# A change to a kernel

A Trainium2 kernel in raw Bass. Each change is traced through the code before it is run; then its result is given, and at the end why.

## The inputs

From the reference program:

~~~python
D_MODEL = 1024
BATCH = 1
SEQ = 256
DEPTH = 1
MEM_LEN = 256
ATT_HEADS = 8
ATT_HEAD_DIM = 64
ATT_WIDTH = ATT_HEADS * ATT_HEAD_DIM
MOBA_BLOCK = 256
MOBA_TOPK = 3
QUERY_CHUNK = 32
REL_BUCKETS = 32
REL_MAX_DIST = 128
CONV_WIDTH = D_MODEL // 2
CONV_K = 3
XATT_HEADS = 4
XATT_HEAD_DIM = 128
XATT_WIDTH = XATT_HEADS * XATT_HEAD_DIM
N_BRANCH = 3
N_EXPERTS = 32
TOP_K = 4
D_EXPERT = D_MODEL
SWIGLU_LIMIT = 7.0
SWIGLU_ALPHA = 1.702
ROUTE_BLOCK = 128
EPS = 1e-5
NEG = -1e30
IN_COLS = 3 * ATT_WIDTH + 3 * CONV_WIDTH + XATT_WIDTH + N_BRANCH * D_MODEL
kernel_name = "hybrid_moba_shortconv_xattn_moe"
_drawn_inputs = setup_inputs
def setup_inputs(seed: int = 0) -> dict:
    key = jax.random.key(seed)
    ks = jax.random.split(key, 24)
    f32 = jnp.float32
    L = DEPTH
    def nrm(k, shape, fan_in):
        return jax.random.normal(k, shape, f32) * (fan_in ** -0.5)
    def gain(k, shape):
        return 1.0 + 0.05 * jax.random.normal(k, shape, f32)
    return {
        "x": jax.random.normal(ks[0], (BATCH, SEQ, D_MODEL), f32),
        "mem": jax.random.normal(ks[1], (BATCH, MEM_LEN, D_MODEL), f32),
        "rel_bias": 0.3 * jax.random.normal(ks[2], (REL_BUCKETS, ATT_HEADS), f32),
        "norm_mix_g": gain(ks[3], (L, D_MODEL)),
        "w_in": nrm(ks[4], (L, D_MODEL, IN_COLS), D_MODEL),
        "b_gate": 0.1 * jax.random.normal(ks[5], (L, N_BRANCH, D_MODEL), f32),
        "conv_w": nrm(ks[6], (L, CONV_K, CONV_WIDTH), CONV_K),
        "norm_mem_g": gain(ks[7], (L, D_MODEL)),
        "w_mem_kv": nrm(ks[8], (L, D_MODEL, 2 * XATT_WIDTH), D_MODEL),
        "w_br_att": nrm(ks[9], (L, ATT_WIDTH, D_MODEL), ATT_WIDTH),
        "w_br_conv": nrm(ks[10], (L, CONV_WIDTH, D_MODEL), CONV_WIDTH),
        "w_br_xatt": nrm(ks[11], (L, XATT_WIDTH, D_MODEL), XATT_WIDTH),
        "w_out": nrm(ks[12], (L, D_MODEL, D_MODEL), D_MODEL),
        "norm_ffn_g": gain(ks[13], (L, D_MODEL)),
        "w_router": nrm(ks[14], (L, D_MODEL, N_EXPERTS), D_MODEL),
        "b_router": 0.01 * jax.random.normal(ks[15], (L, N_EXPERTS), f32),
        "w_gu": nrm(ks[16], (L, N_EXPERTS, D_MODEL, 2 * D_EXPERT), D_MODEL),
        "b_gu": 0.01 * jax.random.normal(ks[17], (L, N_EXPERTS, 2 * D_EXPERT), f32),
        "w_down": nrm(ks[18], (L, N_EXPERTS, D_EXPERT, D_MODEL), D_EXPERT),
        "b_down": 0.01 * jax.random.normal(ks[19], (L, N_EXPERTS, D_MODEL), f32),
        "norm_final_g": gain(ks[20], (D_MODEL,)),
    }
def setup_inputs(seed=0):
    import zlib
    import numpy as np
    out = dict(_drawn_inputs(seed))
    spreads = {}
    factors = {'norm_mem_g': 3.748, 'b_router': 3.136, 'b_gu': 8.0, 'b_down': 8.0}
    for name, (base, spread) in spreads.items():
        noise = np.random.default_rng([zlib.crc32(name.encode()), seed]).standard_normal(out[name].shape)
        drawn = base * np.exp(spread * noise) if base else spread * noise
        out[name] = __import__('jax').numpy.asarray(drawn.astype(out[name].dtype))
    for name, factor in factors.items():
        out[name] = (out[name] * factor).astype(out[name].dtype)
    return out
~~~

## The kernel

This version passes the check below. Parts that the changes do not touch are left out, as marked.

~~~python
import concourse.bass as bass
from concourse import mybir
import numpy as np
import math
from contextlib import ExitStack
P = 128
D = 1024
S = 256
M = 256
ATT_H, ATT_D = 8, 64
X_H, X_D = 4, 128
CONV = 512
E = 32
TOPK = 4
BUCKETS = 32
MAX_DIST = 128
EPS = 1e-5
NEG = -1e30
LIMIT = 7.0
ALPHA = 1.702
F = D
KC = D // P
TT = S // P
SLOTS = 64
PASSES = S // SLOTS
STEPS = PASSES * E
TOEP = 3 * P - 1
RING = 16
PIECE = 2048
DRING = 4
IN_ORDER = 4
QA, KA, VA, CB, CC, CU, QX, GL = 0, 512, 1024, 1536, 2048, 2560, 3072, 3584
PROJ = ([("w_mem_kv", 256 * j) for j in range(4)]
        + [("w_in", col + 256 * j) for col in (QA, KA, VA, CC, CU, QX, CB) for j in range(2)])
BRANCHES = [(1, "w_br_conv"), (0, "w_br_att"), (2, "w_br_xatt")]
GROUPS = [(b, w, half) for b, w in BRANCHES for half in range(2)]
N_PROJ = len(PROJ)
FIRST_HEAD = N_PROJ - ATT_H
N_MIX = N_PROJ + 3 * len(GROUPS) + 4
FIRST_CONV = PROJ.index(("w_in", CU))
HEADS = ATT_H + X_H
MIX_RING = 12
def merged_tile(n):
    return GROUPS[n // 2][2] * 4 + (n % 2) * 2
def mixer_slot(p):
    return (p + 8 - (N_MIX - MIX_RING)) % MIX_RING
def mixer_loads(p):
    return sum(mixer_slot(q) == mixer_slot(p) for q in range(p + 1))
def loads_before(slot):
    return sum(mixer_slot(q) == slot for q in range(N_MIX))
C_ID, C_TRI, C_SLOT, C_HALF, C_PICK = 0, P, 2 * P, 3 * P, 4 * P
C_KEPT = C_PICK + STEPS + 1
def shape_constants():
# ... lines 54 to 57 left out
    c[:, C_SLOT:C_SLOT + P] = np.tile(np.arange(SLOTS), 2)[None]
# ... lines 59 to 73 left out
def trunk_layer(nc, a, out, scratch):
    ctx = ExitStack()
    with ctx:
        build(nc, a, out, scratch, ctx)
def build(nc, a, out, scratch, ctx):
# ... lines 79 to 82 left out
    ALU = mybir.AluOpType
    ACT = mybir.ActivationFunctionType
    AX = mybir.AxisListType
    def sb(name, shape, dt=fp32):
        return nc.alloc_sbuf_tensor(name, shape, dt)
    at_of = {}
    def region(name, shape):
        tensor = sb(name, shape)
        at_of[name] = nc.sbuf_base - 4 * math.prod(shape[1:])
        return tensor
    def rounded(name, shape, where, at):
        return nc.alloc_sbuf_tensor_at(name, shape, fp32r, offset=at_of[where] + 4 * at)
    ring = region("ring", [P, RING, PIECE])
    dring = region("dring", [P, DRING, PIECE])
    region_x = region("region_x", [P, 2048])
    region_h = region("region_h", [P, 2048])
    region_r = region("region_r", [P, 6152])
# ... lines 100 to 105 left out
    mask = nc.alloc_sbuf_tensor_at("mask", [P, TT, E], mybir.dt.bfloat16,
                                   offset=at_of["region_r"] + 4 * 5384)
# ... lines 108 to 110 left out
    norm = sb("norm", [P, 4, 8])
    more_i32 = sb("more_i32", [1, 1], i32)
    best_u = sb("best_u", [P, TT, 8], u32)
    ident = consts[:, C_ID:C_ID + P]
    before = consts[:, C_TRI:C_TRI + P]
# ... lines 116 to 134 left out
    merged_low = rounded("merged_low", [P, KC, S], "dring", 3 * PIECE)
    merged_high = rounded("merged_high", [P, KC, S], "region_r", 0)
# ... lines 137 to 141 left out
    x2 = mem_nat
# ... lines 143 to 146 left out
    h2 = x_nat
# ... lines 148 to 168 left out
    hidT = region_r[:, 3072:3584]
    x2T = region_r[:, 0:2048].rearrange("p (c t) -> p c t", c=KC)
    logit_parts = region_r[:, 4096:4352]
    place = region_r[:, 4096:4096 + 2 * (STEPS + 1)].rearrange("p (t s) -> p t s", t=TT)
    wexp = region_r[:, 4354:4354 + 2 * (STEPS + 1)].rearrange("p (t s) -> p t s", t=TT)
    gat = region_r[:, 4612:4612 + TT * SLOTS].rearrange("p (t s) -> p t s", t=TT)
    sca = region_r[:, 4740:4740 + TT * P].rearrange("p (t s) -> p t s", t=TT)
    w_slot = region_r[:, 6132:6133]
    unused = region_r[:, 3584:3584 + TT * P]
    logit = region_r[:, 5316:5380].rearrange("p (t e) -> p t e", t=TT)
    best = region_r[:, 5476:5492].rearrange("p (t k) -> p t k", t=TT)
    best_i = region_r[:, 5492:5508].rearrange("p (t k) -> p t k", t=TT)
    elog = region_r[:, 4612:4676].rearrange("p (t e) -> p t e", t=TT)
    gain_out = ring[:, 8, 0:D]
    rank = region_r[:, 5508:5572].rearrange("p (t e) -> p t e", t=TT)
    small = region_r[:, 5572:5588]
    w_rt = region_r[:, 5588:5844].rearrange("p (c e) -> p c e", c=KC)
    b_rt = region_r[:, 5844:5876]
    wexpT = region_r[0:E, 5876:6132]
    bank = [nc.alloc_psum_tensor(f"bank{n}", [P, 512], fp32) for n in range(8)]
    acc = [bank[0:2], bank[2:4]]
    gate_ps, lin_ps, tr_ps, y_ps = bank[4], bank[5], bank[6], bank[7]
    def sem(name):
        return ctx.enter_context(nc.semaphore(name))
    x_in = [sem(f"x_in{t}") for t in range(TT)]
    mem_in = [sem(f"mem_in{t}") for t in range(TT)]
    table_in, flip_in, rows_in, bias_in, scratch_out = sem("table_in"), sem("flip_in"), sem("rows_in"), sem("bias_in"), sem("scratch_out")
    x_again_in, b_gu_in, b_down_in, router_in = sem("x_again_in"), sem("b_gu_in"), sem("b_down_in"), sem("router_in")
    final_gain_in, out_done = sem("final_gain_in"), sem("out_done")
    piece_in = [sem(f"piece_in{n}") for n in range(RING)]
    down_in = [sem(f"down_in{n}") for n in range(DRING)]
    pieces_used, downs_used = sem("pieces_used"), sem("downs_used")
    cols_done, dist_done, bias_flipped = sem("cols_done"), sem("dist_done"), sem("bias_flipped")
    hT_done, scores_done = sem("hT_done"), sem("scores_done")
    probsT_done, pv_done, branch_done = sem("probsT_done"), sem("pv_done"), sem("branch_done")
    x2T_done, logit_parts_done, logits_done, rank_done = sem("x2T_done"), sem("logit_parts_done"), sem("logits_done"), sem("rank_done")
    wexpT_done, acc_done = sem("wexpT_done"), sem("acc_done")
    gathered, scaT_done, hidT_done, scattered = sem("gathered"), sem("scaT_done"), sem("hidT_done"), sem("scattered")
    w_high_ready, w_low_ready = sem("w_high_ready"), sem("w_low_ready")
    gained, act_high, hT_parts = sem("gained"), sem("act_high"), sem("hT_parts")
    conv_high, conv_parts, y_att_high_ready = sem("conv_high"), sem("conv_parts"), sem("y_att_high_ready")
    merged_high_ready, merged_parts = sem("merged_high_ready"), sem("merged_parts")
    cols_sb, dist_sb, mean_done, normed = sem("cols_sb"), sem("dist_sb"), sem("mean_done"), sem("normed")
    bias_sb = sem("bias_sb")
    proj_sb, att_scores_read, top_ready = sem("proj_sb"), sem("att_scores_read"), sem("top_ready")
    probs_ready, merged_sb, x2_sb, h2_sb = sem("probs_ready"), sem("merged_sb"), sem("x2_sb"), sem("h2_sb")
    x2T_sb, logit_parts_sb, w_rt_ready, counting_ready = sem("x2T_sb"), sem("logit_parts_sb"), sem("w_rt_ready"), sem("counting_ready")
    best_ready, mask_sb, weights_sb, wexpT_sb = sem("best_ready"), sem("mask_sb"), sem("weights_sb"), sem("wexpT_sb")
    passes_ready = sem("passes_ready")
# ... lines 218 to 220 left out
    sum_ready, fin_sb, dve_step = sem("sum_ready"), sem("fin_sb"), sem("dve_step")
    x2T_copied = sem("x2T_copied")
    sq_done, root_done, exp_done, probsT_sb = sem("sq_done"), sem("root_done"), sem("exp_done"), sem("probsT_sb")
    y_att_sb, gates_sb, router_exp = sem("y_att_sb"), sem("gates_sb"), sem("router_exp")
# ... lines 225 to 227 left out
    def _(sp):
        def mixer_piece(p, src, chunks):
            if p >= MIX_RING:
                sp.wait_ge(pieces_used, p - MIX_RING + 1)
            q = mixer_slot(p)
            sp.dma_start(ring[:, q, :].rearrange("p (c n) -> p c n", c=chunks), src).then_inc(piece_in[q], 16)
        sp.dma_start(table_hot, a["table_hot"]).then_inc(table_in, 16)
        for t in range(TT):
            sp.dma_start(mem_nat[:, t, :], a["mem"][0, t * P:(t + 1) * P, :]).then_inc(mem_in[t], 16)
        sp.dma_start(rows, a["rows"]).then_inc(rows_in, 16)
        sp.dma_start(consts[:, :], a["consts"][:, 0:C_KEPT]).then_inc(rows_in, 16)
        p = 0
        for name, col in PROJ:
            if p == 1:
                for t in range(TT):
                    sp.dma_start(x_nat[:, t, :], a["x"][0, t * P:(t + 1) * P, :]).then_inc(x_in[t], 16)
                sp.dma_start(flip, a["consts"][:, C_KEPT:]).then_inc(flip_in, 16)
            if p == 3:
                sp.wait_ge(bias_in, 16)
            mixer_piece(p, a[name][0, :, col:col + 256].rearrange("(c p) n -> p c n", p=P), KC)
            p += 1
        for b, name, half in GROUPS:
            for j in range(2):
                col = GL + b * D + half * 512 + j * 256
                mixer_piece(p, a["w_in"][0, :, col:col + 256].rearrange("(c p) n -> p c n", p=P), KC)
                p += 1
            mixer_piece(p, a[name][0, :, half * 512:half * 512 + 512].rearrange("(c p) n -> p c n", p=P), 4)
            p += 1
        for j in range(4):
            mixer_piece(p, a["w_out"][0, j * 256:(j + 1) * 256, :].rearrange("(c p) n -> p c n", p=P), 2)
            p += 1
        sp.wait_ge(y_att_sb, ATT_H // 2 + X_H)
        sp.dma_start(x_again, a["x"][0].rearrange("(t p) d -> p t d", p=P)).then_inc(x_again_in, 16)
        def expert_up(expert, slot0, uses, chunks=range(KC)):
            for c in chunks:
                if uses is not None:
                    sp.wait_ge(pieces_used, uses + c)
                sp.dma_start(ring[:, slot0 + c, :],
                             a["w_gu"][0, bass.ds(expert, 1), c * P:(c + 1) * P, :].rearrange("e p n -> (e p) n"))\
                  .then_inc(piece_in[slot0 + c], 16)
        def expert_down(expert, uses):
            for j in range(DRING):
                if uses is not None:
                    sp.wait_ge(downs_used, uses + j)
                sp.dma_start(dring[:, j, :].rearrange("p (c n) -> p c n", c=2),
                             a["w_down"][0, bass.ds(expert, 1), j * 256:(j + 1) * 256, :]
                             .rearrange("e (c p) n -> p (e c) n", p=P)).then_inc(down_in[j], 16)
        expert_up(0, 8, N_MIX - MIX_RING + 1, range(MIX_RING - 8))
        expert_up(1, 0, N_MIX - 7)
        expert_up(0, 8, None, range(MIX_RING - 8, KC))
        expert_down(0, None)
        sp.wait_ge(passes_ready, 1)
        more = sp.value_load(more_i32[0:1, 0:1], min_val=0, max_val=PASSES - 1)
        with sp.Fori(0, more * (E // 2) + (E // 2 - 1 - IN_ORDER)) as i:
            expert_up((i * 2 + 2) % E, 8, i * 16 + (N_MIX - RING + 17))
            expert_down((i * 2 + 1) % E, i * 8 + 1)
            expert_up((i * 2 + 3) % E, 0, i * 16 + (N_MIX - RING + 25))
            expert_down((i * 2 + 2) % E, i * 8 + 5)
        ups, downs = more * (KC * E) + (N_MIX - RING + 1), more * (DRING * E) + (1 - DRING)
        e0 = E - 2 * IN_ORDER
        expert_down(e0 - 1, downs + DRING * (e0 - 1))
        with sp.Fori(0, IN_ORDER) as i:
            for u in range(2):
                e = i * 2 + (e0 + u)
                expert_up(e, 8 * (1 - u), ups + e * KC)
                expert_down(e, downs + e * DRING)
        sp.wait_ge(pieces_used, more * (KC * E) + (KC * (E - 1) + N_MIX))
        sp.dma_start(b_down, a["b_down"][0]).then_inc(b_down_in, 16)
        sp.dma_start(gain_out, a["norm_final_g"].unsqueeze(0).broadcast_to([P, D])).then_inc(final_gain_in, 16)
        for t in range(TT):
            sp.wait_ge(fin_sb, t + 1)
            sp.dma_start(out[0, t * P:(t + 1) * P, :], x2[:, t, :]).then_inc(out_done, 16)
        sp.wait_ge(out_done, 16 * TT)
    @block.gpsimd
    def _(pool):
# ... lines 303 to 307 left out
        pool.wait_ge(scratch_out, 16)
        pool.dma_start(bias, bass.AP(scratch.tensor, 0, [[1, P], [384, ATT_H], [1, 2 * P]])).then_inc(bias_in, 16)
        pool.wait_ge(conv_parts, 2)
        pool.dma_start(b_gu, a["b_gu"]).then_inc(b_gu_in, 16)
# ... lines 312 to 315 left out
    def _(act):
        act.wait_ge(mean_done, 1)
        act.activation(norm[:, 0, 4:6], norm[:, 0, 2:4], ACT.Sqrt)
        def square_sums(src, into, n, t):
            act.activation(into[:, t, :], src[:, t, :], ACT.Square, accum_out=norm[:, n, t:t + 1]).then_inc(sq_done, 1)
        def root(n):
            act.wait_ge(mean_done, n + 2)
            act.activation(norm[:, n, 4:6], norm[:, n, 2:4], ACT.Sqrt).then_inc(root_done, 1)
        def w_high_part(p):
            if p >= N_MIX:
                return
            q = mixer_slot(p)
            act.wait_ge(piece_in[q], 16 * mixer_loads(p))
            if p >= 3:
                act.wait_ge(pieces_used, p - 2)
            act.activation(w_high[p % 3][:, :], ring[:, q, :], ACT.Copy).then_inc(w_high_ready, 1)
        def act_high_part(u, src, dst):
            act.wait_ge(gained, u + 1)
            t, half = u % 4 // 2, u % 2
            cut = (slice(None), slice(4 * half, 4 * half + 4), slice(t * P, (t + 1) * P))
            act.activation(dst[cut], src[cut], ACT.Copy).then_inc(act_high, 1)
# ... lines 337 to 366 left out
        def probsT_copy(hh):
            act.wait_ge(probsT_done, hh + 1)
            n = 384 if hh < ATT_H else 512
            act.activation(probsT[hh % 2][:, 0:n], bank[4][:, 0:n], ACT.Copy).then_inc(probsT_sb, 1)
        def pv_high(hh):
            if hh < ATT_H and hh % 2 == 0:
                return
            u, dst = ((hh // 2, y_att_high[:, hh // 2, :]) if hh < ATT_H else
                      (hh - ATT_H // 2, y_x_high[:, hh - ATT_H, :]))
            act.wait_ge(pv_done, u + 1)
            act.activation(dst, bank[5][:, 0:256], ACT.Copy).then_inc(y_att_high_ready, 1)
        def heads(j):
            if 0 <= j - 2 < HEADS:
                probsT_copy(j - 2)
            if 0 <= j - 3 < HEADS:
                pv_high(j - 3)
            if 0 <= j < HEADS:
                exp(j)
        for p in range(N_PROJ):
# ... lines 386 to 389 left out
            if PROJ[p][0] == "w_in" and CB <= PROJ[p][1] < CC:
                k = (PROJ[p][1] - CB) // P
                act.wait_ge(proj_sb, p + 1)
                act.activation(y_conv_high[:, k:k + 2, :], y_conv[:, k:k + 2, :], ACT.Copy).then_inc(conv_high, 1)
            heads(p - FIRST_HEAD)
        def sigmoid(n):
            b, _, half = GROUPS[n // 2]
            act.wait_ge(pieces_used, N_PROJ + 3 * (n // 2) + n % 2 + 1)
            if n >= 2:
                act.wait_ge(merged_sb, n - 1)
            for k in range(2):
                tile = b * 8 + half * 4 + (n % 2) * 2 + k
                last = act.activation(sig[n % 2][:, k * 256:k * 256 + 256], bank[n % 2][:, k * 256:k * 256 + 256],
                                      ACT.Sigmoid, bias=b_gate[:, tile:tile + 1])
            last.then_inc(gates_sb, 1)
        def merged_high_part(n):
            if n < 8:
                return
            tile = merged_tile(n)
            act.wait_ge(merged_sb, n + 1)
            act.activation(merged_high[:, tile:tile + 2, :], merged[:, tile:tile + 2, :], ACT.Copy)\
                .then_inc(merged_high_ready, 1)
# ... lines 412 to 426 left out
            act.wait_ge(x2T_done, u + 1)
            act.activation(x2T[:, 4 * u:4 * u + 4, 0:P], bank[6 + u][:, :].rearrange("p (c t) -> p c t", c=4), ACT.Copy)\
                .then_inc(x2T_copied, 1)
        for t in range(TT):
            act.wait_ge(x2_sb, 2 * t + 2)
            act.wait_ge(sq_done, 2 * TT + t)
            square_sums(x2, squares2, 2, t)
        root(2)
        act.wait_ge(best_ready, 1)
        for t in range(TT):
            last = act.activation(elog[:, t, :], logit[:, t, :], ACT.Exp, bias=small[:, t:t + 1])
        last.then_inc(router_exp, 1)
        act.wait_ge(passes_ready, 1)
        more = act.value_load(more_i32[0:1, 0:1], min_val=0, max_val=PASSES - 1)
        with act.Fori(0, more * (E // 2) + E // 2) as i:
            for u in range(2):
                s = i * 2 + u
                act.wait_ge(g_ready, s + 1)
                act.activation(sg, g_sb, ACT.Sigmoid, scale=ALPHA).then_inc(sig_ready, 1)
                act.wait_ge(scaT_done, s + 1)
                act.wait_ge(y_ready, s + 1)
                act.activation(unused, y_ps[:, 0:TT * P], ACT.Copy, accum_out=w_slot).then_inc(w_slot_ready, 1)
                act.wait_ge(hidT_done, s + 1)
                act.activation(hidT, tr_ps[:, :], ACT.Copy).then_inc(hidT_sb, 1)
                act.wait_ge(downs_used, (s + 1) * DRING)
                act.wait_ge(w_slot_ready, s + 1)
                act.activation(y_parts[0:64, 0:512], y_ps[0:64, :], ACT.Copy, scale=w_slot[0:64, :])
# ... lines 454 to 456 left out
        for t in range(TT):
            act.wait_ge(sum_ready, t + 1)
            square_sums(x2, h2, 3, t)
            act.wait_ge(mean_done, 5 + t)
            act.activation(norm[:, 3, 4 + t:5 + t], norm[:, 3, 2 + t:3 + t], ACT.Sqrt).then_inc(root_done, 1)
    @block.vector
    def _(dve):
        steps = [0]
        def link(ins):
            steps[0] += 1
            ins.then_inc(dve_step, 1)
            dve.wait_ge(dve_step, steps[0])
        dve.memset(norm[:, 0, 2:4], 1.0).then_inc(mean_done, 1)
        dve.memset(counting[:, 1, :], 1.0)
        dve.memset(z[:, :, 0:2], 0.0)
        def rstd(n):
            dve.wait_ge(sq_done, TT * (n + 1))
            dve.tensor_scalar(norm[:, n, 2:4], norm[:, n, 0:2], 1.0 / D, EPS, ALU.mult, ALU.add).then_inc(mean_done, 1)
            dve.wait_ge(root_done, n + 1)
            link(dve.reciprocal(norm[:, n, 6:8], norm[:, n, 4:6]))
        def normalise(n, src, dst, done):
            for t in range(TT):
                dve.tensor_scalar(dst[:, t, :], src[:, t, :], norm[:, n, 6 + t:7 + t], None, ALU.mult).then_inc(done, 1)
        def with_gain(ps, gain, dst, half, t, done):
            g4 = gain[:, 4 * half:4 * half + 4].unsqueeze(2).broadcast_to([P, 4, P])
            dve.tensor_tensor(dst[:, 4 * half:4 * half + 4, t * P:(t + 1) * P],
                              ps[:, :].rearrange("p (c t) -> p c t", c=4), g4, ALU.mult).then_inc(done, 1)
        dve.wait_ge(dist_done, 1)
        dve.tensor_copy(bias_of_dist, bank[3][0:ATT_H, 0:TOEP]).then_inc(dist_sb, 1)
        dve.wait_ge(cols_done, 1)
        dve.tensor_copy(cols[:, :], bank[2][:, 0:60]).then_inc(cols_sb, 1)
        def act_low_parts(u0, src, high, low):
            for u in range(u0, u0 + 4):
                dve.wait_ge(act_high, u + 1)
                t, half = u % 4 // 2, u % 2
                cut = (slice(None), slice(4 * half, 4 * half + 4), slice(t * P, (t + 1) * P))
                dve.tensor_tensor(low[cut], src[cut], high[cut].bitcast(fp32), ALU.subtract).then_inc(hT_parts, 1)
        def w_low_part(p):
            if p >= N_MIX:
                return
            q = mixer_slot(p)
            if p == 1:
                dve.wait_ge(w_low_ready, 1)
            dve.wait_ge(w_high_ready, p + 1)
            dve.tensor_tensor(w_low[q][:, :], ring[:, q, :], w_high[p % 3][:, :].bitcast(fp32), ALU.subtract)\
                .then_inc(w_low_ready, 1)
# ... lines 503 to 565 left out
        def head_norm(hh):
            dve.wait_ge(exp_done, hh + 1)
            link(dve.reciprocal(top[:, hh, :], sums[:, hh, :]))
            pr = probs[hh % 2]
            cuts = (slice(0, 256), slice(256, 384 if hh < ATT_H else 512))
            for n, cut in enumerate(cuts):
                last = dve.tensor_scalar(pr[:, cut], pr[:, cut], top[:, hh, n:n + 1], None, ALU.mult)
            last.then_inc(probs_ready, 1)
        def pv_low(hh):
            if hh < ATT_H and hh % 2 == 0:
                return
            u = hh // 2 if hh < ATT_H else hh - ATT_H // 2
            high, low, k = (y_att_high, y_att_low, hh // 2) if hh < ATT_H else (y_x_high, y_x_low, hh - ATT_H)
            dve.wait_ge(y_att_high_ready, u + 1)
            dve.tensor_tensor(low[:, k, :], bank[5][:, 0:256], high[:, k, :].bitcast(fp32), ALU.subtract)\
                .then_inc(y_att_sb, 1)
        def heads_before(j):
            if 0 <= j - 4 < HEADS:
                pv_low(j - 4)
            if 0 <= j - 1 < HEADS:
                head_norm(j - 1)
        def conv_low(k):
            dve.wait_ge(conv_high, k // 2 + 1)
            dve.tensor_tensor(y_conv_low[:, k:k + 2, :], y_conv[:, k:k + 2, :],
                              y_conv_high[:, k:k + 2, :].bitcast(fp32), ALU.subtract).then_inc(conv_parts, 1)
# ... lines 591 to 608 left out
        def combine(n):
# ... lines 610 to 613 left out
            if n % 2:
                dve.wait_ge(pieces_used, N_PROJ + 3 * g + 3)
            else:
                dve.wait_ge(branch_done, g + 1)
            if g < 2:
                dve.tensor_tensor(dst, bank[6 + n % 2][:, :], sig[n % 2], ALU.mult).then_inc(merged_sb, 1)
            else:
                link(dve.tensor_tensor(sig[n % 2], bank[6 + n % 2][:, :], sig[n % 2], ALU.mult))
                dve.wait_ge(merged_sb, n)
                dve.tensor_tensor(dst, dst, sig[n % 2], ALU.add).then_inc(merged_sb, 1)
        def merged_low_part(n):
            if n < 8:
                return
            tile = merged_tile(n)
            dve.wait_ge(merged_high_ready, n - 7)
            dve.tensor_tensor(merged_low[:, tile:tile + 2, :], merged[:, tile:tile + 2, :],
                              merged_high[:, tile:tile + 2, :].bitcast(fp32), ALU.subtract).then_inc(merged_parts, 1)
        heads_before(ATT_H)
        for g in range(len(GROUPS)):
# ... lines 633 to 651 left out
        dve.tensor_copy(b_parts[0:64, :], b_gu[0:64, :])
        link(dve.tensor_copy(y_parts[64:128, :], b_gu[64:128, :]))
        link(dve.tensor_tensor(b_parts[64:128, :], b_gu[64:128, :], y_parts[64:128, :].bitcast(fp32), ALU.subtract))
        dve.wait_ge(router_in, 32)
        dve.tensor_tensor(w_rt, w_rt, g_ffn.unsqueeze(2).broadcast_to([P, KC, E]), ALU.mult).then_inc(w_rt_ready, 1)
        dve.tensor_copy(counting[:, 0, :], before).then_inc(counting_ready, 1)
        link(dve.memset(zero[:, :], 0.0))
        dve.tensor_copy(scaT[:, :, :].rearrange("p t s -> p (t s)"), zero[:, 0:1].broadcast_to([P, TT * P])).then_inc(scaT_sb, 1)
        dve.tensor_copy(y_parts[:, :], zero[:, 0:1].broadcast_to([P, 1024])).then_inc(y_ready, 1)
        dve.memset(stats[:, 0, 0:1, :], 0.0).then_inc(hidT_sb, 1)
        dve.memset(stats[:, 1, 0:1, :], 0.0).then_inc(up_read, 1)
        dve.wait_ge(x_again_in, 16)
        dve.wait_ge(pieces_used, N_MIX)
        for t in range(TT):
            for half in range(2):
                cut = slice(half * 512, half * 512 + 512)
                dve.tensor_tensor(x2[:, t, cut], bank[2 + 2 * t + half][:, :], x_again[:, t, cut], ALU.add).then_inc(x2_sb, 1)
        for u in range(2):
            dve.wait_ge(x2T_done, u + 3)
            dve.tensor_copy(x2T[:, 4 * u:4 * u + 4, P:2 * P], bank[u][:, :].rearrange("p (c t) -> p c t", c=4))\
                .then_inc(x2T_sb, 1)
        for t in range(TT):
            dve.wait_ge(logit_parts_done, t + 1)
            dve.tensor_copy(logit_parts[:, t * P:(t + 1) * P], bank[4 - t][:, 0:P]).then_inc(logit_parts_sb, 1)
        rstd(2)
        dve.wait_ge(logits_done, 1)
        for t in range(TT):
            last = dve.scalar_tensor_tensor(logit[:, t, :], bank[5][:, t * E:(t + 1) * E], norm[:, 2, 6 + t:7 + t], b_rt,
# ... lines 680 to 682 left out
        link(dve.max(best[:, 1, :], logit[:, 1, :]))
        dve.tensor_scalar(small[:, 0:2], best[:, :, 0], -1.0, None, ALU.mult).then_inc(best_ready, 1)
        dve.max_index(best_u[:, 0, :], best[:, 0, :], logit[:, 0, :])
        link(dve.max_index(best_u[:, 1, :], best[:, 1, :], logit[:, 1, :]))
        link(dve.tensor_copy(best_i, best_u[:, :, :]))
        for k in range(TOPK):
            for t in range(TT):
                if k == 0:
                    last = dve.tensor_scalar(mask[:, t, :], slot_no[:, 0:E], best_i[:, t, 0:1], None, ALU.is_equal)
                else:
                    last = dve.scalar_tensor_tensor(mask[:, t, :], slot_no[:, 0:E], best_i[:, t, k:k + 1],
                                                    mask[:, t, :], ALU.is_equal, ALU.add)
            if k < TOPK - 1:
                link(last)
        last.then_inc(mask_sb, 1)
        dve.wait_ge(x2_sb, 2 * TT)
        normalise(2, x2, h2, h2_sb)
        dve.wait_ge(router_exp, 1)
        dve.wait_ge(mask_sb, 1)
        link(dve.tensor_tensor(elog, elog, mask[:, :, :], ALU.mult))
        link(dve.tensor_reduce(small[:, 2:4], elog, AX.X, ALU.add))
        link(dve.reciprocal(small[:, 4:6], small[:, 2:4]))
        for t in range(TT):
            for b in range(PASSES):
                last = dve.tensor_scalar(wexp[:, t, b * E:(b + 1) * E], elog[:, t, :], small[:, 4 + t:5 + t], None, ALU.mult)
        dve.memset(wexp[:, :, STEPS:], 0.0)
        last = dve.memset(place[:, :, STEPS:], -1.0)
        last.then_inc(weights_sb, 1)
        dve.wait_ge(rank_done, 1)
        link(dve.scalar_tensor_tensor(rank, bank[4][:, 0:TT * E].rearrange("p (t e) -> p t e", t=TT), 1.0, mask[:, :, :],
                                      ALU.add, ALU.mult))
        for b in range(PASSES):
            dve.tensor_scalar(place[:, :, b * E:(b + 1) * E], rank, -1.0 - SLOTS * b, None, ALU.add)
        link(dve.tensor_reduce(small[:, 6:7], bank[4][:, TT * E:(TT + 1) * E], AX.X, ALU.max))
        link(dve.tensor_scalar(small[:, 7:8], small[:, 6:7], float(SLOTS), None, ALU.is_gt))
        for b in range(2, PASSES):
            link(dve.scalar_tensor_tensor(small[:, 6 + b:7 + b], small[:, 6:7], float(SLOTS * b),
                                          small[:, 5 + b:6 + b], ALU.is_gt, ALU.add))
        dve.tensor_copy(more_i32[0:1, 0:1], small[0:1, 5 + PASSES:6 + PASSES]).then_inc(passes_ready, 1)
        def gather_matrix(s):
            for t in range(TT):
                last = dve.tensor_scalar(gat[:, t, :], slot_no[:, 0:SLOTS], place[:, t, bass.ds(s, 1)], None, ALU.is_equal)
            last.then_inc(gat_ready, 1)
        def scatter_matrix(s):
            for t in range(TT):
                last = dve.tensor_scalar(sca[:, t, :], slot_no, place[:, t, bass.ds(s, 1)], wexp[:, t, bass.ds(s, 1)],
                                         ALU.is_equal, ALU.mult)
            last.then_inc(sca_ready, 1)
        def bias_selector(s):
            dve.tensor_scalar(sel[:, :], half_of, pick[:, bass.ds(s, 1)], None, ALU.mult).then_inc(sel_ready, 1)
        gather_matrix(0)
        bias_selector(0)
        scatter_matrix(0)
        dve.wait_ge(wexpT_done, 1)
        dve.tensor_copy(wexpT, bank[7][0:E, 0:TT * P]).then_inc(wexpT_sb, 1)
        dve.wait_ge(gathered, 1)
        dve.tensor_tensor(xg, tr_ps[:, :].rearrange("p (c s) -> p c s", c=KC),
                          g_ffn.unsqueeze(2).broadcast_to([P, KC, SLOTS]), ALU.mult).then_inc(xg_sb, 1)
        more = dve.value_load(more_i32[0:1, 0:1], min_val=0, max_val=PASSES - 1)
        with dve.Fori(0, more * (E // 2) + E // 2) as i:
            for u in range(2):
                s = i * 2 + u
                dve.wait_ge(gathered, s + 1)
                gather_matrix(s + 1)
                dve.wait_ge(pieces_used, (s + 1) * KC + N_MIX)
                dve.tensor_scalar(g_sb, gate_ps[:, :], LIMIT, None, ALU.min).then_inc(g_ready, 1)
                dve.tensor_scalar(hid, lin_ps[:, :], LIMIT, -LIMIT, ALU.min, ALU.max).then_inc(up_read, 1)
                dve.wait_ge(g_ready, s + 1)
                dve.wait_ge(up_read, s + 2)
                dve.scalar_tensor_tensor(hid, hid, 1.0, g_sb, ALU.add, ALU.mult).then_inc(hid_half, 1)
                dve.wait_ge(hid_half, s + 1)
                dve.wait_ge(sig_ready, s + 1)
                dve.tensor_tensor(hid, hid, sg, ALU.mult).then_inc(hid_ready, 1)
                dve.wait_ge(w_slot_ready, s + 1)
                dve.wait_ge(scattered, s + 1)
# ... lines 758 to 761 left out
                dve.tensor_tensor(xg, tr_ps[:, :].rearrange("p (c s) -> p c s", c=KC),
                                  g_ffn.unsqueeze(2).broadcast_to([P, KC, SLOTS]), ALU.mult).then_inc(xg_sb, 1)
                scatter_matrix(s + 1)
                dve.wait_ge(downs_used, (s + 1) * DRING)
                dve.wait_ge(y_high, s + 1)
                dve.scalar_tensor_tensor(y_parts[64:128, 0:512], y_ps[0:64, :], w_slot[0:64, :],
# ... lines 768 to 787 left out
    def _(pe):
        mm, transpose = pe.matmul, pe.transpose
        def parts(p, chunks):
            pe.wait_ge(w_low_ready, p + 1)
            return [w.rearrange("p (c n) -> p c n", c=chunks) for w in (w_high[p % 3][:, :], w_low[mixer_slot(p)][:, :])]
        def product(dst, lhsT, rhs, at_l, at_r, first, last):
            for n, (l, r) in enumerate(((0, 0), (0, 1), (1, 0))):
                ins = mm(dst, lhsT[l][at_l], rhs[r][at_r], start=first and n == 0, stop=last and n == 2)
            return ins
        def transposed(src, u, out_bank, done):
            t, half = u // 2, u % 2
            for c in range(4):
                last = transpose(out_bank[:, c * P:(c + 1) * P], src[:, t, (4 * half + c) * P:(4 * half + c + 1) * P], ident)
            last.then_inc(done, 1)
# ... lines 802 to 842 left out
        def probs_transposed(hh):
            pe.wait_ge(probs_ready, hh + 1)
            if hh:
                pe.wait_ge(probsT_sb, hh)
            pr, dst = probs[hh % 2], bank[4]
            moves = ([(0, 256), (128, 0), (256, 128)] if hh < ATT_H else
                     [(k * 256 + t * P, t * 256 + k * P) for k in range(2) for t in range(TT)])
            for to, at in moves:
                last = transpose(dst[:, to:to + P], pr[:, at:at + P], ident)
            last.then_inc(probsT_done, 1)
# ... lines 853 to 870 left out
        def heads(j):
            if 0 <= j < HEADS:
                scores(j)
            if 0 <= j - 2 < HEADS:
                probs_transposed(j - 2)
            if 0 <= j - 3 < HEADS:
                values(j - 3)
        pe.wait_ge(hT_parts, 4)
        for p in range(N_PROJ):
# ... lines 880 to 886 left out
            if p in (3, 4):
# ... lines 888 to 891 left out
                for j in range(2 * (p - 3), 2 * (p - 2)):
                    if j >= 2:
                        pe.wait_ge(bias_sb, j - 1)
                    mm(bank[2 + j % 2][:, :], flip, bias[:, 2 * j:2 * j + 2, :].rearrange("p h k -> p (h k)"),
                       start=True, stop=True).then_inc(bias_flipped, 1)
            heads(p - FIRST_HEAD)
        def gate_logits(n):
            w = parts(N_PROJ + 3 * (n // 2) + n % 2, KC)
            if n < 2:
                pe.wait_ge(proj_sb, N_PROJ - 1 + n)
            else:
                pe.wait_ge(gates_sb, n - 1)
            for k in range(2):
                for c in range(KC):
                    last = product(bank[n % 2][:, k * 256:k * 256 + 256], w, (hT_high, hT_low),
                                   (slice(None), c, slice(k * P, (k + 1) * P)), (slice(None), c, slice(0, S)),
                                   c == 0, c == KC - 1)
            last.then_inc(pieces_used, 1)
        def branch(g, second):
            b = GROUPS[g][0]
# ... lines 912 to 915 left out
            else:
                pe.wait_ge(y_att_sb, ATT_H // 2 + (X_H if b == 2 else 0))
            if g:
                pe.wait_ge(merged_sb, 2 * g - 1 + second)
            for k in range(2):
                at = (2 * second + k) * P
                for c in range(4):
                    last = product(bank[6 + second][:, k * 256:k * 256 + 256], w, y,
                                   (slice(None), c, slice(at, at + P)), (slice(None), c, slice(0, S)), c == 0, c == 3)
            last.then_inc(pieces_used if second else branch_done, 1)
        for g in range(len(GROUPS)):
            gate_logits(2 * g)
            heads(ATT_H + 2 * g)
            gate_logits(2 * g + 1)
            branch(g, 0)
            heads(ATT_H + 2 * g + 1)
            branch(g, 1)
        pe.wait_ge(exp_done, HEADS)
        pe.wait_ge(probsT_sb, HEADS)
        pe.wait_ge(y_att_sb, ATT_H // 2 + X_H)
        for j in range(4):
            pe.wait_ge(merged_parts, 2 if j < 2 else 4)
            w = parts(N_MIX - 4 + j, 2)
            for k in range(2):
                c = 2 * j + k
                for t in range(TT):
                    for half in range(2):
                        last = product(bank[2 + 2 * t + half][:, :], (merged_high, merged_low), w,
                                       (slice(None), c, slice(t * P, (t + 1) * P)),
                                       (slice(None), k, slice(half * 512, half * 512 + 512)), c == 0, c == KC - 1)
            last.then_inc(pieces_used, 1)
        def scatter(start, stop):
            for t in range(TT):
                for half in range(2):
                    last = mm(acc[t][half][:, :], scaT[:, t, :], y_parts[:, half * 512:half * 512 + 512],
                              start=start, stop=stop)
            return last
        pe.wait_ge(merged_sb, 12)
        pe.wait_ge(gates_sb, 12)
        for u in range(4):
            pe.wait_ge(x2_sb, u + 1)
            transposed(x2, u, bank[(6, 7, 0, 1)[u]], x2T_done)
        pe.wait_ge(w_rt_ready, 1)
        for t in range(TT):
            pe.wait_ge(x2T_sb if t else x2T_copied, 2)
            for c in range(KC):
                at = 32 * (c % 4)
# ... lines 963 to 973 left out
        pe.wait_ge(counting_ready, 1)
        pe.wait_ge(mask_sb, 1)
        triangle, ones = counting[:, 0, :], counting[:, 1, :]
        mm(bank[4][:, 0:E], triangle, mask[:, 0, :], start=True, stop=True)
        mm(bank[4][:, E:2 * E], ones, mask[:, 0, :], start=True, stop=False)
        mm(bank[4][:, E:2 * E], triangle, mask[:, 1, :], start=False, stop=True)
        mm(bank[4][:, 2 * E:3 * E], ones, mask[:, 0, :], start=True, stop=False)
        mm(bank[4][:, 2 * E:3 * E], ones, mask[:, 1, :], start=False, stop=True).then_inc(rank_done, 1)
        def gather(s):
            pe.wait_ge(gat_ready, s + 1)
            for c in range(KC):
                for t in range(TT):
                    last = mm(tr_ps[:, c * SLOTS:(c + 1) * SLOTS], h2[:, t, c * P:(c + 1) * P], gat[:, t, :],
                              start=(t == 0), stop=(t == TT - 1))
            last.then_inc(gathered, 1)
        pe.wait_ge(h2_sb, TT)
        gather(0)
        pe.wait_ge(weights_sb, 1)
        for t in range(TT):
            last = mm(bank[7][0:E, t * P:(t + 1) * P], wexp[:, t, 0:E], ident, start=True, stop=True)
        last.then_inc(wexpT_done, 1)
        pe.wait_ge(wexpT_sb, 1)
        more = pe.value_load(more_i32[0:1, 0:1], min_val=0, max_val=PASSES - 1)
        with pe.Fori(0, more * (E // 2) + E // 2) as i:
            for u in range(2):
                s = i * 2 + u
                slot0 = 8 if u == 0 else 0
                pe.wait_ge(sel_ready, s + 1)
                pe.wait_ge(up_read, s + 1)
                for k, ps in enumerate((gate_ps, lin_ps)):
                    mm(ps[:, :], sel[:, :], b_parts[:, k * 512:k * 512 + 512], start=True, stop=False)
                pe.wait_ge(xg_sb, s + 1)
                for c in range(KC):
                    pe.wait_ge(piece_in[slot0 + c], i * 16 + 16 * (loads_before(slot0 + c) + 1))
                    for k, ps in enumerate((gate_ps, lin_ps)):
                        for half in range(2):
                            last = mm(ps[64 * half:64 * half + 64, :], xg[:, c, :],
                                      ring[:, slot0 + c, k * F + half * 512:k * F + half * 512 + 512],
                                      start=False, stop=(c == KC - 1))
                    last.then_inc(pieces_used, 1)
                pe.wait_ge(y_ready, s + 1)
                pe.wait_ge(scaT_sb, s + 1)
# ... lines 1016 to 1030 left out
                for c in range(KC):
                    if c % 2 == 0:
                        pe.wait_ge(down_in[c // 2], (s + 1) * 16)
                    lhsT = hidT[:, (c % 4) * P + 64 * (c // 4):(c % 4) * P + 64 * (c // 4) + 64]
                    for half in range(2):
# ... lines 1036 to 1038 left out
                    if c % 2:
                        last.then_inc(downs_used, 1)
        pe.wait_ge(b_down_in, 16)
        for t in range(TT):
# ... lines 1043 to 1046 left out
        pe.wait_ge(scaT_sb, more * E + (E + 1))
        scatter(False, True).then_inc(acc_done, 1)
_INS = ["x", "mem", "rel_bias", "norm_mix_g", "w_in", "b_gate", "conv_w", "norm_mem_g", "w_mem_kv",
        "w_br_att", "w_br_conv", "w_br_xatt", "w_out", "norm_ffn_g", "w_router", "b_router",
        "w_gu", "b_gu", "w_down", "b_down", "norm_final_g"]
def kernel(**inputs):
# ... lines 1053 to 1066 left out
    for name, value in given.items():
        arrays[f"in_{name}_dram"] = value
        args[name] = nc.dram_tensor(f"in_{name}_dram", value.shape, _mybir.dt.from_np(value.dtype), kind="ExternalInput").ap()
    out = nc.dram_tensor("out_0_dram", (1, S, D), _mybir.dt.float32, kind="ExternalOutput").ap()
    scratch = nc.dram_tensor("bias_scratch", [ATT_H, 384], _mybir.dt.float32, kind="Internal").ap()
# ... lines 1072 to 1075 left out
~~~

## The check

Each version is built for the chip and then run in the instruction-level simulator with its race detector on. The run must end, and the outputs must be finite and agree with the reference within bounds. A version can fail by a data race, a semaphore race, a deadlock, NaN or inf, wrong values, a read of memory that it has not written, or a refusal by the build. The simulator fills memory that was never written with NaN and refuses most reads of bytes that still belong to an earlier tile.

## Change 1, to the kernel above

~~~diff
--- before.py
+++ after.py
@@ -178,7 +178,7 @@
     logit = region_r[:, 5316:5380].rearrange("p (t e) -> p t e", t=TT)
     best = region_r[:, 5476:5492].rearrange("p (t k) -> p t k", t=TT)
     best_i = region_r[:, 5492:5508].rearrange("p (t k) -> p t k", t=TT)
-    elog = region_r[:, 4612:4676].rearrange("p (t e) -> p t e", t=TT)
+    elog = region_r[:, 5876:5940].rearrange("p (t e) -> p t e", t=TT)
     gain_out = ring[:, 8, 0:D]
     rank = region_r[:, 5508:5572].rearrange("p (t e) -> p t e", t=TT)
     small = region_r[:, 5572:5588]
@@ -201,6 +201,7 @@
     cols_done, dist_done, bias_flipped = sem("cols_done"), sem("dist_done"), sem("bias_flipped")
     hT_done, scores_done = sem("hT_done"), sem("scores_done")
     probsT_done, pv_done, branch_done = sem("probsT_done"), sem("pv_done"), sem("branch_done")
+    mixed_done = sem("mixed_done")
     x2T_done, logit_parts_done, logits_done, rank_done = sem("x2T_done"), sem("logit_parts_done"), sem("logits_done"), sem("rank_done")
     wexpT_done, acc_done = sem("wexpT_done"), sem("acc_done")
     gathered, scaT_done, hidT_done, scattered = sem("gathered"), sem("scaT_done"), sem("hidT_done"), sem("scattered")
@@ -258,24 +259,38 @@
             p += 1
         sp.wait_ge(y_att_sb, ATT_H // 2 + X_H)
         sp.dma_start(x_again, a["x"][0].rearrange("(t p) d -> p t d", p=P)).then_inc(x_again_in, 16)
-        def expert_up(expert, slot0, uses, chunks=range(KC)):
-            for c in chunks:
-                if uses is not None:
-                    sp.wait_ge(pieces_used, uses + c)
-                sp.dma_start(ring[:, slot0 + c, :],
-                             a["w_gu"][0, bass.ds(expert, 1), c * P:(c + 1) * P, :].rearrange("e p n -> (e p) n"))\
-                  .then_inc(piece_in[slot0 + c], 16)
+        def up_piece(expert, slot, c):
+            sp.dma_start(ring[:, slot, :], a["w_gu"][0, bass.ds(expert, 1), c * P:(c + 1) * P, :]
+                         .rearrange("e p n -> (e p) n")).then_inc(piece_in[slot], 16)
+        def expert_up(expert, slot0, uses):
+            for c in range(KC):
+                sp.wait_ge(pieces_used, uses + c)
+                up_piece(expert, slot0 + c, c)
+        def down_piece(expert, j):
+            sp.dma_start(dring[:, j, :].rearrange("p (c n) -> p c n", c=2),
+                         a["w_down"][0, bass.ds(expert, 1), j * 256:(j + 1) * 256, :]
+                         .rearrange("e (c p) n -> p (e c) n", p=P)).then_inc(down_in[j], 16)
         def expert_down(expert, uses):
             for j in range(DRING):
-                if uses is not None:
-                    sp.wait_ge(downs_used, uses + j)
-                sp.dma_start(dring[:, j, :].rearrange("p (c n) -> p c n", c=2),
-                             a["w_down"][0, bass.ds(expert, 1), j * 256:(j + 1) * 256, :]
-                             .rearrange("e (c p) n -> p (e c) n", p=P)).then_inc(down_in[j], 16)
-        expert_up(0, 8, N_MIX - MIX_RING + 1, range(MIX_RING - 8))
-        expert_up(1, 0, N_MIX - 7)
-        expert_up(0, 8, None, range(MIX_RING - 8, KC))
-        expert_down(0, None)
+                sp.wait_ge(downs_used, uses + j)
+                down_piece(expert, j)
+        for n in range(MIX_RING):
+            used = N_MIX - MIX_RING + 1 + n
+            sp.wait_ge(pieces_used, used)
+            if n < MIX_RING - 8:
+                up_piece(0, 8 + n, n)
+            else:
+                up_piece(1, n - (MIX_RING - 8), n - (MIX_RING - 8))
+            if used == N_PROJ + 11:
+                up_piece(0, 12, 4)
+            if used == N_PROJ + 12:
+                down_piece(0, 2)
+            if used == N_PROJ + 17:
+                down_piece(0, 0)
+                down_piece(0, 1)
+            if used > N_MIX - 3:
+                up_piece(0, 13 + (used - 1) % 3, 5 + (used - 1) % 3)
+        down_piece(0, 3)
         sp.wait_ge(passes_ready, 1)
         more = sp.value_load(more_i32[0:1, 0:1], min_val=0, max_val=PASSES - 1)
         with sp.Fori(0, more * (E // 2) + (E // 2 - 1 - IN_ORDER)) as i:
@@ -436,6 +451,10 @@
         for t in range(TT):
             last = act.activation(elog[:, t, :], logit[:, t, :], ACT.Exp, bias=small[:, t:t + 1])
         last.then_inc(router_exp, 1)
+        for t in range(TT):
+            act.activation(h2[:, t, :], x2[:, t, :], ACT.Copy, scale=norm[:, 2, 6 + t:7 + t]).then_inc(h2_sb, 1)
+        act.wait_ge(wexpT_done, 1)
+        act.activation(wexpT, bank[7][0:E, 0:TT * P], ACT.Copy).then_inc(wexpT_sb, 1)
         act.wait_ge(passes_ready, 1)
         more = act.value_load(more_i32[0:1, 0:1], min_val=0, max_val=PASSES - 1)
         with act.Fori(0, more * (E // 2) + E // 2) as i:
@@ -661,9 +680,12 @@
         dve.memset(stats[:, 0, 0:1, :], 0.0).then_inc(hidT_sb, 1)
         dve.memset(stats[:, 1, 0:1, :], 0.0).then_inc(up_read, 1)
         dve.wait_ge(x_again_in, 16)
-        dve.wait_ge(pieces_used, N_MIX)
         for t in range(TT):
             for half in range(2):
+                if 2 * t + half < 3:
+                    dve.wait_ge(mixed_done, 2 * t + half + 1)
+                else:
+                    dve.wait_ge(pieces_used, N_MIX)
                 cut = slice(half * 512, half * 512 + 512)
                 dve.tensor_tensor(x2[:, t, cut], bank[2 + 2 * t + half][:, :], x_again[:, t, cut], ALU.add).then_inc(x2_sb, 1)
         for u in range(2):
@@ -695,30 +717,10 @@
             if k < TOPK - 1:
                 link(last)
         last.then_inc(mask_sb, 1)
-        dve.wait_ge(x2_sb, 2 * TT)
-        normalise(2, x2, h2, h2_sb)
-        dve.wait_ge(router_exp, 1)
-        dve.wait_ge(mask_sb, 1)
-        link(dve.tensor_tensor(elog, elog, mask[:, :, :], ALU.mult))
-        link(dve.tensor_reduce(small[:, 2:4], elog, AX.X, ALU.add))
-        link(dve.reciprocal(small[:, 4:6], small[:, 2:4]))
-        for t in range(TT):
-            for b in range(PASSES):
-                last = dve.tensor_scalar(wexp[:, t, b * E:(b + 1) * E], elog[:, t, :], small[:, 4 + t:5 + t], None, ALU.mult)
-        dve.memset(wexp[:, :, STEPS:], 0.0)
-        last = dve.memset(place[:, :, STEPS:], -1.0)
-        last.then_inc(weights_sb, 1)
         dve.wait_ge(rank_done, 1)
         link(dve.scalar_tensor_tensor(rank, bank[4][:, 0:TT * E].rearrange("p (t e) -> p t e", t=TT), 1.0, mask[:, :, :],
                                       ALU.add, ALU.mult))
-        for b in range(PASSES):
-            dve.tensor_scalar(place[:, :, b * E:(b + 1) * E], rank, -1.0 - SLOTS * b, None, ALU.add)
-        link(dve.tensor_reduce(small[:, 6:7], bank[4][:, TT * E:(TT + 1) * E], AX.X, ALU.max))
-        link(dve.tensor_scalar(small[:, 7:8], small[:, 6:7], float(SLOTS), None, ALU.is_gt))
-        for b in range(2, PASSES):
-            link(dve.scalar_tensor_tensor(small[:, 6 + b:7 + b], small[:, 6:7], float(SLOTS * b),
-                                          small[:, 5 + b:6 + b], ALU.is_gt, ALU.add))
-        dve.tensor_copy(more_i32[0:1, 0:1], small[0:1, 5 + PASSES:6 + PASSES]).then_inc(passes_ready, 1)
+        link(dve.tensor_scalar(place[:, :, 0:E], rank, -1.0, None, ALU.add))
         def gather_matrix(s):
             for t in range(TT):
                 last = dve.tensor_scalar(gat[:, t, :], slot_no[:, 0:SLOTS], place[:, t, bass.ds(s, 1)], None, ALU.is_equal)
@@ -731,10 +733,27 @@
         def bias_selector(s):
             dve.tensor_scalar(sel[:, :], half_of, pick[:, bass.ds(s, 1)], None, ALU.mult).then_inc(sel_ready, 1)
         gather_matrix(0)
+        for b in range(1, PASSES):
+            dve.tensor_scalar(place[:, :, b * E:(b + 1) * E], rank, -1.0 - SLOTS * b, None, ALU.add)
+        link(dve.tensor_reduce(small[:, 6:7], bank[4][:, TT * E:(TT + 1) * E], AX.X, ALU.max))
+        link(dve.tensor_scalar(small[:, 7:8], small[:, 6:7], float(SLOTS), None, ALU.is_gt))
+        for b in range(2, PASSES):
+            link(dve.scalar_tensor_tensor(small[:, 6 + b:7 + b], small[:, 6:7], float(SLOTS * b),
+                                          small[:, 5 + b:6 + b], ALU.is_gt, ALU.add))
+        dve.tensor_copy(more_i32[0:1, 0:1], small[0:1, 5 + PASSES:6 + PASSES]).then_inc(passes_ready, 1)
+        dve.wait_ge(router_exp, 1)
+        dve.wait_ge(mask_sb, 1)
+        link(dve.tensor_tensor(elog, elog, mask[:, :, :], ALU.mult))
+        link(dve.tensor_reduce(small[:, 2:4], elog, AX.X, ALU.add))
+        link(dve.reciprocal(small[:, 4:6], small[:, 2:4]))
+        for t in range(TT):
+            for b in range(PASSES):
+                last = dve.tensor_scalar(wexp[:, t, b * E:(b + 1) * E], elog[:, t, :], small[:, 4 + t:5 + t], None, ALU.mult)
+        dve.memset(wexp[:, :, STEPS:], 0.0)
+        last = dve.memset(place[:, :, STEPS:], -1.0)
+        last.then_inc(weights_sb, 1)
         bias_selector(0)
         scatter_matrix(0)
-        dve.wait_ge(wexpT_done, 1)
-        dve.tensor_copy(wexpT, bank[7][0:E, 0:TT * P]).then_inc(wexpT_sb, 1)
         dve.wait_ge(gathered, 1)
         dve.tensor_tensor(xg, tr_ps[:, :].rearrange("p (c s) -> p c s", c=KC),
                           g_ffn.unsqueeze(2).broadcast_to([P, KC, SLOTS]), ALU.mult).then_inc(xg_sb, 1)
@@ -936,13 +955,16 @@
         for j in range(4):
             pe.wait_ge(merged_parts, 2 if j < 2 else 4)
             w = parts(N_MIX - 4 + j, 2)
-            for k in range(2):
+            order = [(k, t, half) for k in range(2) for t in range(TT) for half in range(2)]
+            if j == 3:
+                order = [(k, t, half) for t in range(TT) for half in range(2) for k in range(2)]
+            for n, (k, t, half) in enumerate(order):
                 c = 2 * j + k
-                for t in range(TT):
-                    for half in range(2):
-                        last = product(bank[2 + 2 * t + half][:, :], (merged_high, merged_low), w,
-                                       (slice(None), c, slice(t * P, (t + 1) * P)),
-                                       (slice(None), k, slice(half * 512, half * 512 + 512)), c == 0, c == KC - 1)
+                last = product(bank[2 + 2 * t + half][:, :], (merged_high, merged_low), w,
+                                              (slice(None), c, slice(t * P, (t + 1) * P)),
+                                              (slice(None), k, slice(half * 512, half * 512 + 512)), c == 0, c == KC - 1)
+                if j == 3 and n in (1, 3, 5):
+                    last.then_inc(mixed_done, 1)
             last.then_inc(pieces_used, 1)
         def scatter(start, stop):
             for t in range(TT):
@@ -990,7 +1012,7 @@
         gather(0)
         pe.wait_ge(weights_sb, 1)
         for t in range(TT):
-            last = mm(bank[7][0:E, t * P:(t + 1) * P], wexp[:, t, 0:E], ident, start=True, stop=True)
+            last = transpose(bank[7][0:E, t * P:(t + 1) * P], wexp[:, t, 0:E], ident)
         last.then_inc(wexpT_done, 1)
         pe.wait_ge(wexpT_sb, 1)
         more = pe.value_load(more_i32[0:1, 0:1], min_val=0, max_val=PASSES - 1)
~~~

### Trace

**Step 1. The hunks, in order.**
- `elog` moves from `region_r` 4612:4676 to 5876:5940.
- A semaphore `mixed_done` is added.
- SP: `expert_up`/`expert_down` are split into pieces. The first loads of ring slots 12..15 and `dring` 0..2 get new points.
- ACT: writes `h2` (with `h2_sb`) and `wexpT` from bank 7 (with `wexpT_sb`).
- DVE: the `x2` adds wait on `mixed_done` 1..3, then `pieces_used` 40.
- DVE: the softmax-weights block moves from before `rank_done` to after `passes_ready`. `place[:, :, 0:E]` is computed first. `normalise(2, ...)` and the `wexpT` copy are removed.
- PE: `w_out` order for j == 3 becomes bank by bank, and the `wexp` product becomes a `transpose` into bank 7.

**Step 2. `elog` bytes.** Does 5876:5940 collide? `b_rt` ends at 5876 and `w_slot` starts at 6132. `wexpT` covers 5876:6132 on partitions 0..31. ACT writes `elog`, then DVE masks and reduces it and makes `wexp`, then `weights_sb`. PE waits on `weights_sb`, transposes and raises `wexpT_done`, and only then does ACT write `wexpT`. That chain orders the overlap. The old place, 4612, is now taken early by `gat` (4612:4740) through `gather_matrix(0)`, so the move is needed. Earlier aliases of 5876 may sit in left-out lines and are not guessed at.

**Step 3. SP ring counts.** N_PROJ = 18, N_MIX = 40, and `mixer_slot(p)` = (p - 20) % 12.
- n = 0: used = 29, piece 28 is consumed, slot 8. `up_piece(0, 8, 0)` agrees.
- n = 4: used = 33, piece 32 is slot 0. `up_piece(1, 0, 0)` agrees.
- n = 11: used = 40, piece 39 is slot 7, `up_piece(1, 7, 7)`.

The extra loads are slot 12 at 29, `dring` 2 at 30, and `dring` 0 and 1 at 35. Used 38, 39 and 40 give (used-1)%3 = 1, 2, 0, so slots 14, 15, 13 with chunks 6, 7, 5. Expert 0 therefore gets chunks 0..7 in slots 8..15, once each. `down_piece(0, 3)` follows `pieces_used` 40, when PE has finished `merged_low`, which sits at `dring` 3*PIECE. Every `piece_in` and `down_in` is raised by the same number of loads as before, so the loop counts stand.

**Step 4. Are slots 12..15 and `dring` 0..2 free that early?** `w_high[p % 3]` is last read for p = 37, 38, 39 at exactly 38, 39, 40, which matches slots 14, 15, 13 if the three buffers lie there. The tenants are declared in left-out lines. At 29, PE has issued and completed `heads(14)`, which includes `values(11)`, because it precedes `gate_logits(7)`. At 35 the last `gate_logits(11)` has read `hT_high`/`hT_low`. Nothing printed contradicts the points, and nothing printed proves them.

**Step 5. PE order and `mixed_done`.** For j == 3 the order is t, half, k. n = 1, 3, 5 close banks 2, 3, 4, each with c = 7, and n = 7 closes bank 5 and raises `pieces_used` to 40. DVE reads bank 2 after `mixed_done` 1, bank 3 after 2, bank 4 after 3, bank 5 after 40. The Trainium skill's page on PSUM names the collision by bank and quadrant; PE is then on another bank. Start flags come only at c == 0 with j = 0, so sums are unchanged. `x2` is `mem_nat`, whose place is left out.

**Step 6. ACT `h2`.** It reads `x2` and `norm[:, 2, 6 + t]`. ACT has waited on `x2_sb` 2*t + 2 up to 4. `best_ready` comes after `rstd(2)`, whose reciprocal is linked, so the scale is ready. A `[P, 1]` scale on an ACT copy is legal. `h2_sb` gets two increments, and PE waits for `TT` = 2.

**Step 7. ACT `wexpT` and the transpose.** Output [32, 128] comes from `wexp` [128, 32] and a 128-wide identity, all fp32. ACT can read bank 7. PE waits on `wexpT_sb` before its loop reuses bank 7 as `y_ps`. `passes_ready` on DVE precedes `weights_sb` but needs neither, and ACT waits on `wexpT_done` before `passes_ready`. DVE needs nothing from ACT in this stretch beyond `router_exp`, already raised. There is no cycle.

**Step 8. DVE early half.** `rank` is linked, `place[:, :, 0:E]` is linked, and `gather_matrix(0)` reads `place[:, t, 0]` after that link. The later `place` writes b = 1..3 touch columns 32..127. The reduce of bank 4 is before `bias_selector(0)`; PE's first write to bank 4 waits on `sel_ready` 1. The order holds.

**Step 9. DVE late half.** After `link(dve.reciprocal(small[:, 4:6], ...))` the issue order is:
- eight `tensor_scalar` into `wexp`, the t = 0, b = 0 one writing columns 0:32, the t = 1, b = 0 one coming fifth;
- `memset(wexp[:, :, STEPS:])`;
- `memset(place[:, :, STEPS:])` with `last.then_inc(weights_sb, 1)`;
- `bias_selector(0)`;
- `scatter_matrix(0)`, reading `wexp[:, t, bass.ds(s, 1)]` with s = 0.

Which DVE wait lies between the write of `wexp[:, t, 0]` and that read? The last is inside the reciprocal's link, before the writes. `weights_sb` is raised, but only PE waits on it. `bias_selector` has no wait, and `scatter_matrix` has none. In the old order, `wait_ge(rank_done)` and then the `link` on `rank` and several more followed the writes, and those waits on later completions covered `wexp`. The move took them away.

**Step 10. Does queue order cover it?** The skill's VectorE page says that the drain between ops does not make a same-engine read-after-write safe and that the compiler treats it as needing a semaphore. It also says one intervening op removed the measured staleness. Here t = 1's fifth write has three more `wexp` ops, two memsets and a selector behind it, so values on silicon would probably be right. A detector that works from semaphores sees no edge. The kernel's own style agrees: `dve.wait_ge(mask_sb, 1)`, `dve.wait_ge(g_ready, s + 1)` and every `link` are DVE waits on DVE work.

**Step 11. Remaining places.** `place` column 128 is not read by step 0. The first `xg` write waits on `gathered`, raised by PE after `h2_sb` and `gat_ready`. The loop's `scatter_matrix(s + 1)` comes after many own-engine waits.

**Step 12. Weighing.** The ring and `dring` loads rest on unseen aliases but count out well. The one printed hole is `wexp` written and read on DVE with no wait between, present on every schedule. The forecast is a data race report at `scatter_matrix(0)`; the doubt is whether the detector accepts in-order DVE distance.

Verdict before the run: it fails with a data race (chance of passing: 17 in 100).

### Result

The version failed with a data race.

~~~text
RaceCondition: Single-core race (core 0)
READ(region_r) without proper synchronization with prior op WRITE(region_r) which is DVE instruction #272, but this READ is only synchronized with DVE instructions through #271.
Prior Instruction I-1591 : DVE TensorScalarPtr wait:S[dve_step]>=66 out=[dt.float32@region_r_set+4354:[[6152, 128], [1, 32]]] in=[dt.float32@region_r_set+5876:[[6152, 128], [1, 32]], dt.float32@region_r_set+5576:[[6152, 128], [1, 1]]] op0=AluOpType.mult reverse0=False op1=AluOpType.bypass reverse1=False apply_transpose=False is_tensor_scalar_addr=False is_scalar_tensor_tensor=False is_tensor_tensor_scan=False negate_second_output=False 
Current Instruction I-1602 : DVE TensorScalarPtr out=[dt.float32@region_r_set+4740:[[6152, 128], [1, 128]]] in=[dt.float32@consts_set+256:[[641, 128], [1, 128]], dt.float32@region_r_set+4096:[[6152, 128], [1, 1]], dt.float32@region_r_set+4354:[[6152, 128], [1, 1]]] op0=AluOpType.is_equal reverse0=False op1=AluOpType.mult reverse1=False apply_transpose=False is_tensor_scalar_addr=False is_scalar_tensor_tensor=False is_tensor_tensor_scan=False negate_second_output=False 
~~~

## Trying a fix

Step 9 found it: I-1591, DVE #272, writes `wexp` at 4354 (32 columns), and I-1602 in `scatter_matrix(0)` reads 4354 while synchronized only through #271. The repair needs a DVE wait between; `weights_sb`, raised after all the `wexp` and `place` writes, supplies it.

~~~diff
--- before.py
+++ after.py
@@ -754,4 +754,5 @@
         last.then_inc(weights_sb, 1)
         bias_selector(0)
+        dve.wait_ge(weights_sb, 1)
         scatter_matrix(0)
         dve.wait_ge(gathered, 1)
~~~

`weights_sb` is raised once, by the memset after every `wexp` write, so waiting for 1 orders both tiles' reads in `scatter_matrix(0)`. The producer is earlier in the same queue, so no cycle arises, and PE's wait on the same count is unaffected. The `more_i32` load stays covered by the later links. What remains is a hidden second fault, most likely at the early ring loads or in left-out aliases; the odds favour passing. Chance of passing: 85 in 100.

The patched version passed the check.

The pass confirms that one added wait on `weights_sb` closes the race and that no second fault that the check can find was hidden behind it; the patched version was not run on a chip. The wait is a real ordering, so it cures the fault. By the same rule a `link` on the `wexp` memset alone would do as well; that was not run. No run tested the change's other hunks singly.

## Why change 1 failed

A DVE read of DVE-written bytes needs, between the two, a wait on a completion at or after the write or an explicit drain; the race message applies that rule. Before the change, the `link` on `rank` and the links after it waited on DVE completions later than the `wexp` writes. By the measurement in the Trainium skill's VectorE page that one intervening op removed the staleness, probably only the checker objects: seven ops stand between the t = 1 write and its read.

The trace in hindsight. The forecast was right, by the right cause. Step 9 decided it; what step 10 expects of the chip is an inference that no run tested. One false detail, in step 9: "`wait_ge(rank_done)` and then the `link` on `rank`" are said to cover `wexp`. PE raises `rank_done` after `counting_ready` and `mask_sb`, both raised before `wexp` is written, so only the links covered it. The recounted ring numbers (29, 33, 40; slots 14, 15, 13) hold. Steps 2, 4 and 5 left aliases open in left-out lines (`region_r` tenants, ring slots 12 to 15 and `dring` 0 to 2, the place of `mem_nat`); the patched version's pass settles them for the simulator. The race message settles the doubt whether the detector accepts distance on the queue: it does not.

To carry over. When a block that writes a buffer is moved later on one engine, look, between its last write and the next read, for a wait on an own-engine completion at or after that write; links that formerly followed the block may have been the only cover, and a wait on another engine's semaphore counts only if that semaphore's chain includes the write.
